# A change to a kernel

A Trainium2 kernel in raw Bass. Each change is traced through the code before it is run; then its result is given, and at the end why.

## The inputs

From the reference program:

~~~python
D_MODEL = 1024
BATCH = 1
SEQ = 256
DEPTH = 1
HEAD_DIM = 128
HEADS_PER_GROUP = 4
DILATED_GROUPS = ((128, 1), (512, 4), (2048, 16))
N_GROUPS = 3
N_ATTN_HEADS = N_GROUPS * HEADS_PER_GROUP
ATTN_QKV_WIDTH = N_ATTN_HEADS * HEAD_DIM
ATTN_OUT_WIDTH = HEADS_PER_GROUP * HEAD_DIM
BAND_BLOCK = 128
LRU_WIDTH = D_MODEL
LRU_HEADS = 4
LRU_HEAD_DIM = LRU_WIDTH // LRU_HEADS
CONV_WIDTH = 4
LRU_C = 8.0
D_FF = 2816
REL_BUCKETS = 32
REL_MAX_DISTANCE = 2048
NORM_EPS = 1e-6
N_BRANCHES = 2
W_IN_COLS = 3 * ATTN_QKV_WIDTH + 2 * LRU_WIDTH + N_BRANCHES * D_MODEL
GRID_W = 64
CTX_LEN = 256
MIX_WIDTH = D_MODEL
RWKV_WIDTH = MIX_WIDTH // 2
HEAD_SIZE = 64
RWKV_HEADS = RWKV_WIDTH // HEAD_SIZE
FNET_WIDTH = MIX_WIDTH - RWKV_WIDTH
FNET_GROUPS = 8
FNET_GROUP_W = FNET_WIDTH // FNET_GROUPS
DECAY_LORA = 64
ICLR_LORA = 64
GATE_LORA = 128
N_DIR = 2
SHIFT_WIDTH = 3 * RWKV_WIDTH + N_DIR * (DECAY_LORA + ICLR_LORA + GATE_LORA)
IN_WIDTH = SHIFT_WIDTH + FNET_WIDTH
TOP_K = 4
def setup_inputs(seed=0):
    out = dict(first_inputs(seed))
    for name, value in second_inputs(seed + 1).items():
        if name != "x":
            out[name + "_2"] = value
    return out
def setup_inputs(seed=0):
    import zlib
    import numpy as np
    out = dict(_drawn_inputs(seed))
    spreads = {}
    factors = {'lru_b_x': 8.0,
     'lru_b_a': 8.0,
     'ffn2_norm_post': 3.153,
     'b_ada_2': 3.713,
     'w2_decay_2': 8.0,
     'a0_2': 3.046,
     'a2_iclr_2': 3.723,
     'r_k_2': 6.254,
     'k_k_2': 3.706,
     'k_a_2': 3.397,
     'gn_g_2': 8.0,
     'gn_b_2': 32.005,
     'b_fno_2': 26.88,
     'b_router_2': 26.603,
     'b1_2': 27.597,
     'b2_2': 8.0,
     'ln2_b_2': 2.806,
     'ln1_b_2': 2.717}
    for name, (base, spread) in spreads.items():
        noise = np.random.default_rng([zlib.crc32(name.encode()), seed]).standard_normal(out[name].shape)
        drawn = base * np.exp(spread * noise) if base else spread * noise
        out[name] = __import__('jax').numpy.asarray(drawn.astype(out[name].dtype))
    for name, factor in factors.items():
        out[name] = (out[name] * factor).astype(out[name].dtype)
    return out
~~~

## The kernel

This version passes the check below. Parts that the changes do not touch are left out, as marked.

~~~python
import math
from contextlib import ExitStack
import concourse.bass as bass
from concourse import mybir
import numpy as np
F32 = mybir.dt.float32
I32 = mybir.dt.int32
U32 = mybir.dt.uint32
ALU = mybir.AluOpType
ACT = mybir.ActivationFunctionType
AX = mybir.AxisListType.X
P = 128
D = 1024
KD = D // P
S = 256
# ... lines 16 to 20 left out
NHD = NG * HG
DILATION = (1, 4, 16)
BAND = 128
EXT = 384
LH = 8
NEG = -1.0e30
CH = 64
HN = 64
RH = 8
RW = RH * HN
NE = 32
TOPK = 4
BS = 128
NBIG = 4
HALF = 64
MC = 16
CHUNK = 2048
RING = 8
SLOT = 3072
# ... lines 40 to 57 left out
def ffn_slot(tag, j):
    return N_FFN1 + j if tag == "f1" else N_FFN2 + j + min(j, ADA)
IN2_TILES = (3, 3, 3, 3, 2, 2, 2, 2)
def expert_blocks():
# ... lines 62 to 68 stand in the diff
BLOCKS = expert_blocks()
NBLK = len(BLOCKS)
CAPACITY = [HALF] * 2 + [BS] * NBIG + [HALF] * (NE - 2 - NBIG)
assert sorted(r for b in BLOCKS for r in b) == list(range(NE))
W1_AT, W2_AT, MTOT = [], [], 0
for _s in range(NBLK + 1):
    if _s < NBLK:
        W1_AT.append(MTOT)
        MTOT += KD * len(BLOCKS[_s])
    if _s:
        W2_AT.append(MTOT)
# ... lines 80 to 86 stand in the diff
        if s < NBLK:
            for k in range(KD):
                for a in range(len(BLOCKS[s])):
                    used[w1_chunk(s, k, a)] = len(used) + 1
        if s:
# ... lines 92 to 98 stand in the diff
            landings[n] = landed_in[n % MC]
    return used, landings
USED_AT, LANDINGS = chunk_tables()
def shape_constants():
# ... lines 103 to 107 left out
    cols["ident"] = np.eye(P)
# ... lines 109 to 111 left out
        before = (r < c) if d == 0 else (r > c)
# ... lines 113 to 117 left out
        before = (ic < jc) if d == 0 else (ic > jc)
        cols[f"pair{d}"] = np.concatenate([before, before | (ic == jc)], 1)
        after = (ic > jc) if d == 0 else (ic < jc)
# ... lines 121 to 128 left out
    blk = lambda m: np.block([[m, z], [z, m]])
# ... lines 130 to 132 left out
    for tt in range(TT):
# ... lines 134 to 143 left out
    cols["expert"] = np.tile(e, 4)[:, None]
    cols["own"] = (np.arange(P) % NE)[:, None] == np.arange(2)[None]
    cols["room"] = np.tile(BS - np.array(CAPACITY)[None], (P, 1))
    names, at = {}, 0
# ... lines 148 to 166 left out
CONST_AT, CONST_BLOB = shape_constants()
# ... lines 168 to 177 left out
    COL_AT[_name] = _n
    _n += _rows
NCOLS = _n
assert NCOLS <= 2 * P
# ... lines 182 to 192 stand in the diff
              ("sel0", 1), ("perm", 1), ("xs0", 4), ("cnt", 1), ("GT", 1), ("rkT", 1), ("sorted", 1), ("b2g", 1), ("acc0", 2)),
    "dve_2": (("att_max", 8), ("xc", 8), ("log_a", 8), ("gw", 1)),
    "dve_3": (("att_prob", 8),),
    "dve_4": (("attnT", 4),),
# ... lines 197 to 209 left out
def build(nc, x, out):
    with ExitStack() as ctx:
# ... lines 212 to 218 left out
        def up(name):
            shared, base = EVENT.get(name, (name, 0))
            counted[name] = counted.get(name, 0) + 1
            if shared != name:
                counted[shared] = counted.get(shared, 0) + 1
                assert counted[shared] == base + counted[name], name
            return sems(name), 1
        def at(name, n):
            return sems(name), n + EVENT.get(name, (name, 0))[1]
# ... lines 228 to 231 left out
        AW = 21900
# ... lines 233 to 237 left out
        arena = sb("arena", [P, AW])
        ps = ctx.enter_context(nc.psum_tensor("ps", [P, 8, 512], F32))
        shear = nc.dram_tensor("shear", [NHD, P, EXT], F32, kind="Internal")
        def k_(name, lo=0, n=None, rows=P):
            pos, w = CONST_AT[name]
            return const[0:rows, pos + lo:pos + lo + (w if n is None else n)]
        ident = k_("ident")
        def col(name, i=0, n=1):
            return cols[:, COL_AT[name] + i:COL_AT[name] + i + n]
        def area(base, sizes, start=0, limit=None):
            res, pos = [], start
            for shape in sizes:
                n = int(np.prod(shape[1:]))
                v = base[0:shape[0], pos:pos + n]
                if len(shape) == 3:
                    v = v.rearrange("p (a b) -> p a b", b=shape[2])
                elif len(shape) == 4:
                    v = v.rearrange("p (a b c) -> p a b c", b=shape[2], c=shape[3])
                res.append(v)
                pos += n
            assert limit is None or pos <= limit, (pos, limit)
            return res
# ... lines 260 to 264 left out
        bias, = area(arena, [[P, NHD, S]], AW - 3072, AW)
        hot, maskb, ext, table_sb = area(arena, [[32, NG * EXT], [P, NG * EXT], [P, NHD, EXT], [32, NHD]], pos, AW - 3072)
        rows, = area(arena, [[P, 2, P]], pos + 2 * NG * EXT + NHD * EXT + NHD, AW - 3072)
        qT, kT, v, prob, probT = area(arena, [[P, NHD, S], [P, NHD, S], [P, TT, NHD * P], [P, 2, 1152], [P, 1152]], 3072 + 1024, AW - 3072)
        attnT, = area(arena, [[P, HG, S]], 3072, 4096)
        xr, yg, gates, xc, la, lb, lt = area(
            arena, [[P, LH, S + 3], [P, LH, S], [P, 16, S], [P, LH, S], [P, LH, S], [P, LH, S], [P, LH, S]], 4096, AW)
        EARLY = 5
        xr_early, = area(arena, [[P, EARLY, S + 3]], 16768, AW - 3072)
        xrs = [xr_early[:, j, :] if j < EARLY else xr[:, j, :] for j in range(LH)]
        merged = uT
        pT, fT = area(arena, [[P, 16, 2 * S], [P, 4, S]], 0, AW)
        catT, rw, state = area(arena, [[P, 8, S], [P, TT, RW], [P, 2, RH // 2, HN]], 9216)
        hT2, = area(arena, [[P, KD, 2 * S]], 9216)
# ... lines 279 to 287 stand in the diff
            ringf, [[P, 6, RW], [P, 8, RW], [P, RW], [P, RW], [P, RW], [P, RW], [P, RW], [P, RW], [P, HP, P], [P, HP, P],
                    [P, 2 * RH, HN], [P, RH, HN], [P, RH, 2 * HN], [P, 2 * HP, HN], [P, 2 * HP, HN], [P, RW], [P, RW], [P, 2, RW], [P, RW]],
            0, RING * SLOT)
        pairs_of = [[P, 2, HP, P], [P, 2, RH, HN], [P, 2, RH, HN], [P, 2, RH, HN], [P, 2, RW], [P, 2, RW]]
        AR, MbT, MkT, TI, AXs, BK = zip(area(ringf, pairs_of, 17408, RING * SLOT), area(arena, pairs_of, 0, 12 * 2 * S))
        kd = [kd0, kds]
        y1s = kds
        gt = [fT.rearrange("p a b -> p (a b)")[:, 0:RW], fT.rearrange("p a b -> p (a b)")[:, RW:2 * RW],
              shifted[:, 0, :], shifted[:, 1, :]]
        XCS, spec, wbd = area(ringf, [[P, TT, 4, 2 * P], [P, 4, S], [P, 4, P]], 3072, 7168)
        rowb, gated2 = area(arena, [[P, 2, D], [P, D]], 6144, 9216)
        h2T, = area(arena, [[P, KD, S]], 0)
        wr, brb, b2s, b1q, ln1g, ln1b = area(arena, [[P, KD, NE], [P, NE], [NE, D], [P, 512], [P, D], [P, D]], 13312, 17408)
        (acc, rk, gw, mask, lg, top, idxf, ek, idx, cnt, ids, perm, rks, gws, GT, rkT, keys, ccol, rank) = area(
            arena, [[P, TT, D], [P, TT, NE], [P, TT, NE],
                    [P, TT, NE], [P, TT, NE], [P, TT, 8], [P, TT, 8], [P, TT, 4], [P, TT, 8], [1, NE + 1], [1, NE],
                    [P, NE], [P, TT, NE], [P, TT, NE], [NE, S], [NE, S], [P, NE], [P, 1], [P, 1]], 17408, 20576)
# ... lines 305 to 309 left out
        xsT, actT = area(const, [[P, KD, BS], [P, KD, BS]], CONST_AT["cum_exc0"][0], CONST_AT["earlier"][0])
        selT, eq = area(arena, [[P, 3, S], [P, TT, 4, NE]], 12288, 13312)
        sel, selg, mask4, rke, gwe, pcol = area(arena, [[P, TT, BS], [P, TT, BS], [P, TT, 4 * NE], [P, TT], [P, TT], [P, 1]], 20640, 21664)
        rows_dram = nc.dram_tensor("gate_rows", [2, D], F32, kind="Internal")
        def banks(b, n=1):
            return ps[:, b:b + n, :].rearrange("p a b -> p (a b)")
# ... lines 316 to 352 left out
        def landed(e, n):
            e.wait_ge(*at(f"w_landed{n % RING}", landed_at[n]))
        def send(e, n):
# ... lines 356 to 358 left out
            if n >= RING:
                e.wait_ge(*at("w_used", n - RING + 1))
            for dst, src in loads[n]:
                e.dma_start(dst, src).then_inc(sems(f"w_landed{n % RING}"), 16)
# ... lines 363 to 372 left out
        def square_act(a, tag, nh, src, total, event):
            if len(squared) >= 2:
                a.wait_ge(*squared[-2])
            a.activation(unread[nh * (1 + (tag == "p2"))], src, ACT.Square, scale=1.0 / 32, accum_out=total).then_inc(*up(event))
# ... lines 377 to 392 left out
        def pre_scale_dve(d, tag, tt):
# ... lines 394 to 397 left out
            d.tensor_scalar(diag[:, tt, :], ident, r, None, ALU.mult).then_inc(*up("diag"))
# ... lines 399 to 427 left out
        def post_root_act(a, tag, tt, factor):
            a.wait_ge(*at("post_ms", nth(POSTS, tag, TT, tt + 1)))
            a.activation(stat[:, 6 + tt:7 + tt], stat[:, 4 + tt:5 + tt], ACT.Sqrt, scale=factor ** -2).then_inc(*up("post_root"))
# ... lines 431 to 536 left out
        def proj_pe(pe, tag, n, tiles, i0, freed, kt=KD, src=None, width=S, lo=0, bank=lambda i: i % 4):
            landed(pe, n)
            src = uT if src is None else src
# ... lines 540 to 569 left out
        def setup_pe(pe):
            pe.wait_ge(*at("row0_in", 16))
            pe.wait_ge(*at("const_in", 16))
            pe.transpose(ps[:, 7, 0:8], rows[0:8, 0, :], k_("ident", 0, 8, 8)).then_inc(*up("cols_tp"))
        def setup_end_pe(pe):
# ... lines 575 to 577 left out
            pe.transpose(ps[:, 2, P:P + ROWS_B], rows[0:ROWS_B, 1, :], k_("ident", 0, ROWS_B, ROWS_B)).then_inc(*up("cols_tp"))
# ... lines 579 to 602 left out
        def setup_pool(p):
# ... lines 604 to 607 left out
            src = bass.AP(shear, P - 1, [[EXT - 1, P], [P * EXT, NHD], [1, S]])
            p.dma_start(bias[:, :, :], src).then_inc(sems("bias_in"), 16)
# ... lines 610 to 630 left out
        def qkv_out(e, copy, parity):
            e.wait_ge(*at("ext_out", 16 * NHD))
            for t in QK:
                if t[1] % 2 == parity:
                    tile_done(e, "qk", t)
                    dst = qT if t[1] < NHD else kT
                    copy(dst[:, t[1] % NHD, :], ps[:, t[1] % 4, 0:S]).then_inc(*up(f"qk_out{parity}"))
# ... lines 638 to 643 left out
        SPAN = [(0, NG * P), (NG * P, NG * S)]
# ... lines 645 to 698 left out
        def attn_dve(d):
            early_dve(d, 0)
            d.wait_ge(*at("bias_in", 16))
            for i in range(HG + 1):
                if i < HG:
                    for qt in range(TT):
                        lo, w = SPAN[qt]
# ... lines 706 to 720 left out
                if i:
                    for qt in range(TT):
                        c = 8 + 8 * ((i - 1) % 2) + 4 * qt
                        lo, w = SPAN[qt]
# ... lines 725 to 733 left out
        def attn_act(a):
            for i in range(HG + 1):
                if i < HG:
                    for qt in range(TT):
                        c = 8 + 8 * (i % 2) + 4 * qt
                        lo, w = SPAN[qt]
                        p_ = prob[:, i % 2, lo:lo + w]
                        a.wait_ge(*at("att_max", 2 * i + qt + 1))
                        a.activation(p_, p_, ACT.Exp, bias=stat[:, c:c + 1], accum_out=stat[:, c + 1:c + 2]).then_inc(*up("att_exp"))
                        a.wait_ge(*now("att_exp"))
                if i:
                    for qt in range(TT):
                        lo, w = SPAN[qt]
# ... lines 747 to 749 left out
                        a.activation(probT[:, lo:lo + w], banks(3 + qt, 1 + qt)[:, 0:w], ACT.Copy).then_inc(*up("att_pT"))
# ... lines 751 to 801 left out
        def out_pe(pe, n0, src, ready=lambda k: None):
# ... lines 803 to 893 left out
        def softplus_act(a):
# ... lines 895 to 897 left out
            a.activation(z, z, ACT.Exp, scale=-1.0).then_inc(*up("sp_exp"))
            a.wait_ge(*now("sp_exp"))
        def rec_act(a):
# ... lines 901 to 909 left out
            for t in LRU_G:
                tile_done(a, "lru", t)
                dst = lb if t[1] < LH else la
                a.activation(dst[:, t[1] % LH, :], ps[:, lru_bank(t[1]), 0:S], ACT.Sigmoid,
                                        bias=col("lru_b_x" if t[1] < LH else "lru_b_a", t[1] % LH)).then_inc(*up("lru_gate"))
            for j in range(LH):
                a.wait_ge(*at("log_a", j + 1))
                a.wait_ge(*at("lru_gx", j + 1))
                a.activation(lb[:, j, :], la[:, j, :], ACT.Tanh, scale=-1.0).then_inc(*up("lru_tanh"))
            for j in range(LH):
                a.activation(xc[:, j, :], la[:, j, :], ACT.Exp, scale=2.0).then_inc(*up("lru_square"))
# ... lines 921 to 927 left out
        def ln_dve(d, nth_ln, src, dst, gain, shift, s0=32):
            n = len(src)
            mv, rs = stat[:, s0:s0 + 2 * n], stat[:, s0 + 2 * n:s0 + 3 * n]
            part = stat[:, s0 + 3 * n:s0 + 3 * n + 12]
            for i in range(n):
                for half in range(2):
                    d.bn_stats(part[:, 6 * half:6 * half + 6], src[i][:, half * 512:(half + 1) * 512]).then_inc(*up("dve_own"))
                    d.wait_ge(*now("dve_own"))
                d.bn_aggr(mv[:, 2 * i:2 * i + 2], part).then_inc(*up("dve_own"))
# ... lines 937 to 942 left out
            for i in range(n):
                d.tensor_scalar(dst[i], src[i], mv[:, 2 * i:2 * i + 1], rs[:, i:i + 1], ALU.subtract, ALU.mult).then_inc(*up("dve_own"))
                d.wait_ge(*now("dve_own"))
                d.tensor_tensor(dst[i], dst[i], gain, ALU.mult).then_inc(*up("dve_own"))
# ... lines 947 to 1012 left out
        def ctx_act(a, q):
            a.wait_ge(*at("ctx_tp", q + 1))
            a.wait_ge(*at("fold", 4))
            for i in range(2):
                k = 2 * q + i
                a.activation(hT2[:, k, 0:S], ps[:, 3, i * S:(i + 1) * S], ACT.Identity, bias=fold[:, 1, 1, k:k + 1],
                             scale=fold[:, 1, 0, k:k + 1]).then_inc(*up("hT2_ctx"))
        def ctx_dve(d):
            d.wait_ge(*at("ctx_in", 16))
            mv, rs, part = stat[:, 8:12], stat[:, 12:14], stat[:, 14:38]
# ... lines 1023 to 1047 left out
                d.tensor_scalar_add(modT[:, t:t + 8, 0:m], modT[:, t:t + 8, 0:m], 1.0).then_inc(*up("modT"))
# ... lines 1049 to 1053 left out
                d.tensor_tensor(fold[:, m, 1, :], fold[:, m, 1, :], modT[:, 0:8, m], ALU.add).then_inc(*up("fold"))
# ... lines 1055 to 1057 left out
            d.tensor_tensor(fold1[:, 1, :], fold1[:, 1, :], modT[:, 24:32, 0], ALU.add).then_inc(*up("fold1"))
# ... lines 1059 to 1067 left out
        def lat_var_dve(d, tt):
            part, mv = stat[:, 14 + 12 * tt:26 + 12 * tt], stat[:, 38 + 2 * tt:40 + 2 * tt]
# ... lines 1070 to 1086 left out
        def lat_out_act(a, tt, ks):
            for k in ks:
                if k % 4 == 0:
                    a.wait_ge(*at("hT2_tp", 2 * tt + k // 4 + 1))
                a.activation(hT2[:, k, S + tt * P:S + (tt + 1) * P], ps[:, 2 * tt + k // 4, k % 4 * P:(k % 4 + 1) * P], ACT.Identity,
                             bias=fold[:, 0, 1, k:k + 1], scale=fold[:, 0, 0, k:k + 1]).then_inc(*up("hT2_act"))
# ... lines 1093 to 1115 left out
        def in2_pe(pe):
# ... lines 1117 to 1125 left out
            for s, tiles in enumerate(IN2_TILES):
# ... lines 1127 to 1129 left out
                for c in range(tiles):
                    lo = 0 if both(i) else S
# ... lines 1132 to 1146 left out
        def in2_shift_act(a):
            a.wait_ge(*at("cmu", 3))
            for t in IN2:
# ... lines 1150 to 1159 left out
                lo = 0 if both(i) else S
# ... lines 1161 to 1263 left out
        def halves(b, lo, n=HP * HN):
# ... lines 1265 to 1292 left out
        def section_act(a, sec):
            nb = SPREAD[sec]
            for g, (i, what) in enumerate(GROUPS[sec]):
                if what != 1:
                    a.wait_ge(*at("tok_tp", 4 * sec + g + 1))
                    dst = gt[i] if what == "g" else tokv(sec, i, what)
# ... lines 1299 to 1308 left out
        def unit_keys_dve(d, sec, tl):
            d.wait_ge(*at("tok_k", 2 * sec + tl + 1))
            kk = tokv(sec, tl, 3)
            d.tensor_tensor(kk, tokv(sec, tl, 1), kkb, ALU.mult).then_inc(*up("dve_own"))
# ... lines 1313 to 1331 left out
        def decay_pe(pe, v):
# ... lines 1333 to 1338 left out
            elif v:
                pe.wait_ge(*at("fno", 4))
            pe.matmul(ps[:, b0, :], pT[dl, 12, c0:c0 + P], w2d[dl, :], start=True, stop=True).then_inc(*up("wl"))
            pe.matmul(ps[:, b1, :], pT[dl, 13, c0:c0 + P], a2i[dl, :], start=True, stop=True).then_inc(*up("al"))
# ... lines 1343 to 1358 left out
        def turn_pe(pe, v, names):
            row = {"A": (2, AXs[v % 2][:, 0, :], "A"), "B": (3, Bt, "R" if lat(v) else "K"), "K": (0, Kt, "P"), "R": (1, Rt, "C")}
            for name in names:
                b, src, read = row[name]
# ... lines 1363 to 1500 left out
        def w_out2(k):
            lo = k * D if k < 2 else 5120 + (k - 2) * D
# ... lines 1503 to 1588 left out
        def decay_act(a, v):
            a.wait_ge(*at("wl_sum", v + 1))
            a.activation(sgm, sgm, ACT.Tanh, scale=0.5).then_inc(*up("sg"))
            a.wait_ge(*at("al_sum", v + 1))
            a.activation(av, av, ACT.Tanh, scale=0.5).then_inc(*up("rate"))
        def sums_act(a, v):
            dr, q = VISITS[v][1], v % 2
            a.wait_ge(*at("cums", 4 * v + 1))
            a.activation(AXs[q][:, 0, :], ps[:, 2, :], ACT.Exp, bias=k_(f"base{dr}", 0, 1)).then_inc(*up("ex"))
            a.wait_ge(*at("cums", 4 * v + 2))
            a.activation(Kt, ps[:, 3, :], ACT.Exp, bias=k_(f"base{dr}", 2, 1), scale=-1.0).then_inc(*up("ex"))
        def sums_end_act(a, v):
            dr, q = VISITS[v][1], v % 2
            if lat(v):
                a.activation(Rt, ps[:, 3, :], ACT.Exp, bias=k_(f"base{dr}", 1, 1)).then_inc(*up("ex"))
            a.wait_ge(*at("cums", 4 * v + 3))
            a.activation(BK[q][:, 1, :], ps[:, 0, :], ACT.Exp, bias=k_(f"base{dr}", 3, 1)).then_inc(*up("ex"))
            a.wait_ge(*at("cums", 4 * v + 4))
            a.activation(pcs[q], ps[:, 1, 0:2 * HP].rearrange("p (q c) -> p q c", c=2), ACT.Exp, bias=k_("base_all")).then_inc(*up("ex"))
        def turn_act(a, v, names):
            q = v % 2
            col_ = {"A": (2, AR[q][:, 0, :, :]), "B": (3, BT), "K": (0, KT), "R": (1, AR[q][:, 1, :, :])}
            for name in names:
                b, dst = col_[name]
                a.wait_ge(*at("row_tp", nth_row(v, name)))
                a.activation(dst, ps[:, b, :].rearrange("p (q n) -> p q n", n=P), ACT.Copy).then_inc(*up("col"))
        def known_act(a, v):
            a.wait_ge(*at("X_mm", v + 1))
            a.activation(AXs[v % 2][:, 1, :], ps[:, 2, :], ACT.Copy).then_inc(*up("X"))
        def level_act(a, v, l):
            for g in range(2):
                a.wait_ge(*at("Z_mm", 2 * (NL * v + l) + g + 1))
                a.activation(Zs[:, HP * g:HP * (g + 1), :], ps[:, 4 + g, 0:HP * HN].rearrange("p (q n) -> p q n", n=HN), ACT.Copy).then_inc(*up("Z"))
        def solve_act(a, v):
            for g in range(2):
                a.wait_ge(*at("WU_mm", 2 * v + g + 1))
                a.activation(WU[:, HP * g:HP * (g + 1), :], ps[:, g, :].rearrange("p (q n) -> p q n", n=P), ACT.Copy).then_inc(*up("WU"))
        def step_act(a, v, i):
# ... lines 1627 to 1631 left out
            a.activation(state[:, dr, :, :], ps[:, 2 + c, HP * HN:2 * HP * HN].rearrange("p (q n) -> p q n", n=HN), ACT.Copy).then_inc(*up("S"))
# ... lines 1633 to 1695 left out
        def decay_dve(d, v):
# ... lines 1697 to 1699 left out
            d.tensor_tensor(sgm, ps[:, b0, :], w0b[:, dr, :], ALU.add).then_inc(*up("wl_sum"))
            d.wait_ge(*at("al", v + 1))
            d.tensor_tensor(av, ps[:, b1, :], a0b[:, dr, :], ALU.add).then_inc(*up("al_sum"))
        def rates_dve(d, v):
            sec, dr, tl = VISITS[v]
            d.wait_ge(*at("rate", v + 1))
            d.scalar_tensor_tensor(kd[v % 2], av, -1.0, kab, ALU.add, ALU.mult).then_inc(*up("dve_own"))
# ... lines 1707 to 1779 left out
        def bonus_dve(d, v):
# ... lines 1781 to 1785 left out
            d.tensor_tensor(o, o, rkb[:, dr, :], ALU.mult).then_inc(*up("rk"))
# ... lines 1787 to 1808 left out
        def output_ahead_dve(d, v):
            sec, dr, tl = VISITS[v]
            tt, o, g = d.tensor_tensor, bonus[:, v % 2, :], y1s
            tt(g, gngb, gt[v - 4], ALU.mult).then_inc(*up("dve_own"))
            tt(o, o, gnbb, ALU.add).then_inc(*up("dve_own"))
# ... lines 1814 to 1829 left out
        def norm_dve(d, v):
# ... lines 1831 to 1837 left out
            tt(y0, y0, gngb, ALU.mult).then_inc(*up("y_norm"))
        def output_dve(d, v):
# ... lines 1840 to 1842 left out
            tt(y0, y0, gnbb, ALU.add).then_inc(*up("dve_own"))
# ... lines 1844 to 1853 left out
        def rwkv_dve(d):
            d.tensor_scalar_mul(kab, kab, 0.5).then_inc(*up("dve_own"))
# ... lines 1856 to 1921 left out
        def load_moe(e):
            def get(dst, src, name="moe_const"):
                e.dma_start(dst, src).then_inc(sems(name), 16)
# ... lines 1925 to 1947 left out
        def mid_pe(pe):
# ... lines 1949 to 1951 left out
            for tt in (1, 0):
# ... lines 1953 to 1957 left out
                for t in range(4):
                    ins = tr(ps[:, 3 - tt, t * P:(t + 1) * P], rw[:, tt, t * P:(t + 1) * P], ident)
                ins.then_inc(*up(f"rw_tp{tt}"))
                pe.wait_ge(*at("catT", 2 - tt))
# ... lines 1962 to 1965 left out
            pe.wait_ge(*at("moe_const", MOE_CONST))
            for tt in (1, 0):
                pe.wait_ge(*at("xhat", 2 - tt))
                for kh in range(2):
# ... lines 1970 to 1975 stand in the diff
                    else:
                        pe.wait_ge(*(at("h2T0", k + 1) if k < 4 else at("h2T0d", k - 3)))
                    ins = mm(ps[:, 7, tt * NE:(tt + 1) * NE], h2T[:, k, tt * P:(tt + 1) * P], wr[:, k, :], start=(k == 0), stop=(k == KD - 1))
                ins.then_inc(*up(f"logits{tt}"))
            bias_up_pe(pe, [k_("own", r, 1) for r in BLOCKS[0]])
# ... lines 1981 to 1986 left out
            pe.wait_ge(*at("mask4", 1))
# ... lines 1988 to 1993 left out
            mm(ps[0:1, 4, 0:NE], k_("expert", 0, 1, NE), perm[0:NE, :], start=True, stop=True)
            mm(ps[0:1, 4, NE:2 * NE], ccol[0:NE, :], perm[0:NE, :], start=True, stop=True).then_inc(*up("ids_mm"))
            pe.wait_ge(*at("gw", 1))
            for tt in range(TT):
                tr(ps[0:NE, 5, tt * P:(tt + 1) * P], gw[:, tt, :], ident)
            for tt in range(TT):
                ins = tr(ps[0:NE, 5, S + tt * P:S + (tt + 1) * P], rk[:, tt, :], ident)
            ins.then_inc(*up("turned"))
        def sorted_pe(pe):
            mm = pe.matmul
            pe.wait_ge(*at("cnt", 1))
            pe.wait_ge(*at("rkT", 1))
            for tt in range(TT):
# ... lines 2007 to 2016 stand in the diff
                a.wait_ge(*at(f"rw_tp{tt}", 1))
# ... lines 2018 to 2023 stand in the diff
                    if k % 4 == 0:
                        a.wait_ge(*at(f"h2_tp{tt}", k // 4 + 1))
                    folded_act(a, h2T[:, k, tt * P:(tt + 1) * P], ps[:, 2 * (1 - tt) + k // 4, k % 4 * P:(k % 4 + 1) * P], k).then_inc(*up(f"h2T{tt}"))
            a.wait_ge(*at("top", 1))
            for tt in range(TT):
                act(ek[:, tt, :], ek[:, tt, :], ACT.Exp).then_inc(*up("ek"))
            a.wait_ge(*at("mask", 1))
            act(mask4.rearrange("p t (r e) -> p t r e", e=NE), mask.unsqueeze(2).to_broadcast([P, TT, 4, NE]), ACT.Copy).then_inc(*up("mask4"))
        def residual_dve(d, tt):
            stt, c = d.scalar_tensor_tensor, 12 * tt
            part, mv = stat[:, c:c + 12], stat[:, 24 + 2 * tt:26 + 2 * tt]
            d.wait_ge(*at(f"gate_in0", 16))
            for nh in range(2):
# ... lines 2037 to 2041 left out
                d.bn_stats(part[:, 6 * nh:6 * nh + 6], h[:, tt, half(nh)]).then_inc(*up("dve_own"))
            d.wait_ge(*now("dve_own"))
            d.bn_aggr(mv, part).then_inc(*up("dve_own"))
# ... lines 2045 to 2052 left out
        def mid_dve(d):
# ... lines 2054 to 2058 left out
            d.wait_ge(*at("h2_tp0", 2))
            for k in range(4, 8):
                folded_dve(d, h2T[:, k, 0:P], ps[:, 3, k % 4 * P:(k % 4 + 1) * P], k).then_inc(*up("h2T0d"))
# ... lines 2062 to 2064 left out
            d.wait_ge(*at("logits1", 1))
            d.wait_ge(*at("logits0", 1))
# ... lines 2067 to 2073 left out
            tt_(ek, top[:, :, 0:TOPK], top[:, :, 0:1].to_broadcast([P, TT, TOPK]), ALU.subtract).then_inc(*up("top"))
# ... lines 2075 to 2086 left out
            d.wait_ge(*at("ek", TT))
            d.tensor_reduce(es, ek, AX, ALU.add).then_inc(*up("dve_own"))
# ... lines 2089 to 2091 left out
            tt_(ek, ek, es.unsqueeze(2).to_broadcast([P, TT, TOPK]), ALU.mult).then_inc(*up("dve_own"))
            d.wait_ge(*now("dve_own"))
            tt_(eq, eq, ek.unsqueeze(3).to_broadcast(every), ALU.mult).then_inc(*up("dve_own"))
# ... lines 2095 to 2098 left out
            select(d, 0, rk, gw, 1).then_inc(sems("sel"), 1)
# ... lines 2100 to 2104 left out
            d.wait_ge(*now("dve_own"))
            ts(keys, keys, rank, None, ALU.is_gt).then_inc(*up("dve_own"))
            d.wait_ge(*now("dve_own"))
            d.tensor_reduce(rank, keys, AX, ALU.add).then_inc(*up("dve_own"))
# ... lines 2109 to 2116 stand in the diff
            d.tensor_reduce(stat[0:1, 61:62], keys[0:1, :], AX, ALU.max).then_inc(*up("dve_own"))
            d.wait_ge(*now("dve_own"))
            d.tensor_copy(ids[0:1, :], ps[0:1, 4, 0:NE])
            d.tensor_copy(cnt[0:1, NE:NE + 1], stat[0:1, 61:62])
# ... lines 2121 to 2127 left out
            d.wait_ge(*now("dve_own"))
            d.wait_ge(*now("sorted"))
            d.wait_ge(*at("gate_in1", 16))
            tt_(b2s, b2s, rowb[0:NE, 1, :], ALU.mult).then_inc(*up("b2g"))
# ... lines 2132 to 2147 stand in the diff
        def moe_sync(e, turns):
            expert = {0: slice(0, 1), 1: slice(1, 2)}
            def room(n):
                if n < 2:
                    pass
                elif n < 8:
                    e.wait_ge(*at("v_end", 4))
                elif n < 14:
                    e.wait_ge(*at("out2_0", 2))
                elif n < MC:
                    e.wait_ge(*at("xhat", 2))
                else:
                    e.wait_ge(*at("m_used", USED_AT[n - MC]))
            for s in range(NBLK + 1):
                if s < NBLK:
                    blk = BLOCKS[s]
                    if s == 1:
                        e.wait_ge(*at("cnt", 1))
# ... lines 2166 to 2176 stand in the diff
                        for a, r in enumerate(blk):
                            n = W2_AT[s - 1] + c * len(blk) + a
                            room(n)
                            w2_load(e, n, expert[r], c)
# ... lines 2181 to 2188 stand in the diff
        def moe_landed(pe, n):
            pe.wait_ge(landing(n)[0], landed_times(n))
        def more_landed(pe, n, turn):
            last = max(m for m in range(MTOT) if m % MC == n and m in LANDINGS)
            pe.wait_ge(landing(n)[0], turn * 16 + (landed_times(last) + 16))
# ... lines 2194 to 2200 stand in the diff
                ins = pe.transpose(ps[:, 4, tt * P:(tt + 1) * P], selg[:, tt, :], ident)
            ins.then_inc(sems("sel_tp"), 1)
        def bias_up_pe(pe, columns):
            w = P // len(columns)
            for q in range(4):
                rows_ = slice(q * NE, (q + 1) * NE)
                for a, c in enumerate(columns):
                    pe.matmul(ps[a * w:(a + 1) * w, q, :], c[rows_, :].to_broadcast([NE, w]), b1q[rows_, :], start=True, stop=False)
        def up_pe(pe, w, k, chunks):
            for q in range(4):
                for a in range(w):
                    n = P // w
                    ins = pe.matmul(ps[a * n:(a + 1) * n, q, :], xsT[:, k, a * n:(a + 1) * n], chunk(chunks[a])[:, q * 512:(q + 1) * 512],
# ... lines 2214 to 2216 left out
        def down_pe(pe, w, c, at_):
            for j in range(2):
                for nh in range(2):
                    for a in range(w):
                        n = P // w
                        lo = j * D + nh * 512
# ... lines 2223 to 2251 left out
        def moe_pe(pe, turns):
            def fetch(s):
                pe.wait_ge(*at("sel", s + 1))
# ... lines 2255 to 2261 left out
            def first(s):
                w = len(BLOCKS[s])
                if s:
                    pe.wait_ge(*at("xs", s + 1))
                    pe.wait_ge(*at("lin", s))
                    bias_up_pe(pe, [perm[:, r:r + 1] for r in BLOCKS[s]])
                for k in range(KD):
                    if s == 0 and k == 0:
                        pe.wait_ge(*at("xs", 1))
                    elif s == 0 and k == 4:
                        pe.wait_ge(*at("xs0", 4))
# ... lines 2273 to 2279 stand in the diff
                w = len(BLOCKS[s])
                pe.wait_ge(*at("actT", s + 1))
                if s + 2 < NBLK:
# ... lines 2283 to 2285 left out
                for c in range(KD // 2):
                    for a in range(w):
                        moe_landed(pe, W2_AT[s] + c * w + a)
# ... lines 2289 to 2319 left out
            def more(i, b, n):
                pe.wait_ge(*at("sel", n + (NBLK + 1)))
                select_tp_pe(pe)
                gather_pe(pe)
                pe.wait_ge(*at("xs", n + (NBLK + 1)))
# ... lines 2325 to 2331 stand in the diff
                pe.wait_ge(*at("act", n + (NBLK + 1)))
                act_tp_pe(pe)
                pe.wait_ge(*at("actT", n + (NBLK + 1)))
                for c in range(KD // 2):
                    more_landed(pe, KD + c, n)
# ... lines 2337 to 2344 left out
        def moe_act(a, turns):
            act = a.activation
            xs_bank = banks(6, 2).rearrange("p (k n) -> p k n", k=KD)
            def fetch(to):
# ... lines 2349 to 2357 stand in the diff
            for s in range(NBLK + 1):
                if s + 1 < NBLK:
                    a.wait_ge(*at("sel_tp", s + 2))
                    fetch((s + 1) % 3)
                if s < NBLK:
                    a.wait_ge(*at("glu", s + 1))
                    act(sig, glu, ACT.Sigmoid, scale=1.702).then_inc(sems("sig"), 1)
# ... lines 2365 to 2367 left out
                if s < NBLK:
                    a.wait_ge(*at("act_tp", s + 1))
                    act(actT[:, :, :], xs_bank, ACT.Copy).then_inc(sems("actT"), 1)
            most = most_tokens(a)
            def more(i, b, n):
# ... lines 2373 to 2377 left out
                act(sig, glu, ACT.Sigmoid, scale=1.702).then_inc(sems("sig"), 1)
                a.wait_ge(*at("act_tp", n + (NBLK + 1)))
                act(actT[:, :, :], xs_bank, ACT.Copy).then_inc(sems("actT"), 1)
            moe_more(a, turns, most, more)
        def select(d, s, ranks, gates_, part):
            w = len(BLOCKS[s])
            n = P // w
            lo, hi = BLOCKS[s][0], BLOCKS[s][-1] + 1
            shape = [P, TT, w, n]
            to = (sel, selg)[part].rearrange("p t (a n) -> p t a n", a=w)
# ... lines 2388 to 2391 left out
        def select_both(d, s):
            select(d, s, rks, gws, 0).then_inc(*up("dve_own"))
            d.wait_ge(*now("dve_own"))
            select(d, s, rks, gws, 1).then_inc(sems("sel"), 1)
        def moe_dve(d, turns):
# ... lines 2397 to 2411 left out
            def add(tt):
                tt_(acc[:, tt, :], acc[:, tt, :], banks(4 + 2 * tt, 2), ALU.add).then_inc(sems("acc"), 1)
            mv, rs, part = stat[:, 32:36], stat[:, 36:38], stat[:, 38:62]
# ... lines 2415 to 2425 left out
            for s in range(NBLK + 1):
                if s < NBLK:
                    d.wait_ge(*at("m_used", W1_AT[s] + KD * len(BLOCKS[s])))
                    hidden(s + 1)
                if s:
                    if s == NBLK:
                        most = most_tokens(d)
                        tt_(rks[:, :, :], rks[:, :, :], k_("room").unsqueeze(1).to_broadcast([P, TT, NE]), ALU.add).then_inc(sems("shifted"), 1)
                        d.wait_ge(*at("shifted", 1))
                    d.wait_ge(*at("m_used", W2_AT[s - 1] + KD // 2 * len(BLOCKS[s - 1])))
# ... lines 2436 to 2458 left out
            def more(i, b, n):
# ... lines 2460 to 2467 left out
                ins.then_inc(sems("sel"), 1)
# ... lines 2469 to 2524 left out
        def load_rows(e, which, name_in):
            for name, n in which:
                at_ = COL_AT[name]
                src = x[name]
                if len(src.shape) == 3:
                    src = src.rearrange("a b c -> (a b c)")
                elif len(src.shape) == 2:
                    src = src.rearrange("a b -> (a b)")
                e.dma_start(rows[at_ % P:at_ % P + n, at_ // P, :], src.rearrange("(r c) -> r c", c=P)).then_inc(sems(name_in), 16)
# ... lines 2534 to 2548 left out
        def _(a):
            a.dma_start(ident, x["const"][:, 0:P]).then_inc(sems("const_in"), 16)
# ... lines 2551 to 2638 left out
    arrays.update(const=CONST_BLOB, hot=BIAS_HOT, mask=BIAS_MASK)
# ... lines 2640 to 2645 left out
~~~

## The check

Each version is built for the chip and then run in the instruction-level simulator with its race detector on. The run must end, and the outputs must be finite and agree with the reference within bounds. A version can fail by a data race, a semaphore race, a deadlock, NaN or inf, wrong values, a read of memory that it has not written, or a refusal by the build. The simulator fills memory that was never written with NaN and refuses most reads of bytes that still belong to an earlier tile.

## Change 1, to the kernel above

~~~diff
--- before.py
+++ after.py
@@ -62,7 +62,7 @@
     singles = [(2 + i,) for i in range(NBIG)]
     pairs = [(r, r + 1) for r in range(2 + NBIG, NE, 2)]
     res, pairs = [], [(0, 1)] + pairs
-    for kind in "222122122212212222":
+    for kind in "222122212212221222":
         res.append((singles if kind == "1" else pairs).pop(0))
     assert not singles and not pairs
     return res
@@ -80,7 +80,7 @@
         MTOT += KD // 2 * len(BLOCKS[_s - 1])
 def w1_chunk(s, k, a):
     w = len(BLOCKS[s])
-    return W1_AT[s] + k * w + a
+    return W1_AT[s] + 2 * (k // 2 * w + a) + k % 2
 def chunk_tables():
     used, landings, landed_in = {}, {}, [0] * MC
     for s in range(NBLK + 1):
@@ -92,7 +92,7 @@
             for i in range(KD // 2 * len(BLOCKS[s - 1])):
                 used[W2_AT[s - 1] + i] = len(used) + 1
     for s in range(NBLK + 1):
-        pieces = [W1_AT[s] + i for i in range(0, KD * len(BLOCKS[s]), 1)] if s < NBLK else []
+        pieces = [W1_AT[s] + i for i in range(0, KD * len(BLOCKS[s]), 2)] if s < NBLK else []
         pieces += [W2_AT[s - 1] + i for i in range(KD // 2 * len(BLOCKS[s - 1]))] if s else []
         for n in pieces:
             landed_in[n % MC] += 1
@@ -182,11 +182,11 @@
 SHARED = {
     "pe_1": (("cols_tp", 2), ("ext_mm", 12), ("qk", 16), ("v", 4), ("att_scores", 8), ("lru", 14), ("rec2", 9),
              ("attb", 6), ("recb", 5), ("ctx_tp", 4), ("gate_tp", 1), ("hT2_tp", 4), ("in2", 12), ("xcs_mm", 8), ("spec_mm", 4), ("fno_mm", 4),
-             ("rw_tp1", 1), ("out2_1", 2), ("rw_tp0", 1), ("out2_0", 2), ("h2_tp1", 2), ("logits1", 1), ("h2_tp0", 2), ("logits0", 1),
+             ("rw_tp1", 1), ("out2_1", 2), ("rw_tp0", 1), ("out2_0", 2), ("h2_tp1", 2), ("fold_mm", 1), ("logits1", 1), ("h2_tp0", 2), ("logits0", 1),
              ("ranks_mm", 1), ("totals_mm", 1), ("ids_mm", 1), ("turned", 1), ("sorted_mm", 1)),
     "act_1": (("sp_exp", 1), ("qk_out0", 12), ("v_out0", 4), ("att_exp", 8), ("gate_out", 10), ("lru_gate", 16),
               ("lru_tanh", 8), ("lru_square", 8), ("lru_sqrt", 1), ("gate_out2", 14), ("cs", 2), ("hT2_ctx", 8), ("hT2_act", 12), ("p_read", 20), ("lora", 2), ("xcs", 8), ("spec", 4),
-              ("fno", 4), ("catT", 2), ("h2T1", 8), ("h2T0", 4), ("ek", 2), ("mask4", 1)),
+              ("fno", 4), ("catT", 2), ("h2T1", 8), ("fold_pairs", 1), ("h2T0", 4), ("ek", 2), ("mask4", 1)),
     "dve_1": (("cols", 3), ("ext", 12), ("qk_out1", 12), ("v_out1", 4), ("att_scored", 8), ("decay8", 1),
               ("lru_gx", 8), ("lru_ratio", 8), ("recT", 1), ("att_merged", 8), ("rec_merged", 8),
               ("modT", 2), ("fold", 4), ("gate_rows", 1), ("hT2", 4), ("cmu", 3), ("x0", 2), ("lat_shift", 16), ("xhat", 2), ("h2T0d", 4), ("top", 1), ("mask", 1), ("ranked", 1),
@@ -279,9 +279,9 @@
         ln0g, ln0b = area(arena, [[P, D], [P, D]], 6400)
         ctxt = xn
         gate8, = area(arena, [[KD, 2, P]], 8448, 9216)
-        w2d, a2i, g2g, w0b, a0b, kkb, kab, gngb, gnbb, rkb, modT, cs, cmu, shifted, fold, fold1 = area(
+        w2d, a2i, g2g, w0b, a0b, kkb, kab, gngb, gnbb, rkb, modT, cs, cmu, shifted, fold, fold1, fold_pairs = area(
             arena, [[P, RW], [P, RW], [P, 2, RW], [P, 2, RW], [P, 2, RW], [P, RW], [P, RW], [P, RW], [P, RW],
-                    [P, 2, RW], [P, 48, 2], [P, 8, 2], [P, 3, 16], [P, 2, 2 * S], [P, 2, 2, 8], [P, 2, 8]], 13312, AW)
+                    [P, 2, RW], [P, 48, 2], [P, 8, 2], [P, 3, 16], [P, 2, 2 * S], [P, 2, 2, 8], [P, 2, 8], [P, 2, 8]], 13312, AW)
         ringf = ring[:, :, :].rearrange("p a b -> p (a b)")
         HP = RH // 2
         (tok_c, tok_l, sgm, av, kd0, Rt, Kt, Bt, BT, KT, ME, Zs, WU, FTs, dec, y0, y1, bonus, kds) = area(
@@ -1970,6 +1970,8 @@
                     for k in range(4 * kh, 4 * kh + 4):
                         ins = tr(ps[:, 2 * (1 - tt) + kh, k % 4 * P:(k % 4 + 1) * P], h[:, tt, k * P:(k + 1) * P], ident)
                     ins.then_inc(*up(f"h2_tp{tt}"))
+                if tt:
+                    fold_pairs_pe(pe)
                 for k in range(KD):
                     if tt:
                         pe.wait_ge(*at("h2T1", k + 1))
@@ -2007,10 +2009,17 @@
                 mm(ps[:, 4, tt * NE:(tt + 1) * NE], rkT[:, tt * P:(tt + 1) * P], perm[0:NE, :], start=True, stop=True)
                 ins = mm(ps[:, 4, (2 + tt) * NE:(3 + tt) * NE], GT[:, tt * P:(tt + 1) * P], perm[0:NE, :], start=True, stop=True)
             ins.then_inc(*up("sorted_mm"))
-        def folded_act(a, dst, src, k):
-            return a.activation(dst, src, ACT.Identity, bias=fold1[:, 1, k:k + 1], scale=fold1[:, 0, k:k + 1])
-        def folded_dve(d, dst, src, k):
-            return d.tensor_scalar(dst, src, fold1[:, 0, k:k + 1], fold1[:, 1, k:k + 1], ALU.mult, ALU.add)
+        def folded_act(a, dst, src, k, fold_=fold1):
+            return a.activation(dst, src, ACT.Identity, bias=fold_[:, 1, k:k + 1], scale=fold_[:, 0, k:k + 1])
+        def folded_dve(d, dst, src, k, fold_=fold1):
+            return d.tensor_scalar(dst, src, fold_[:, 0, k:k + 1], fold_[:, 1, k:k + 1], ALU.mult, ALU.add)
+        def fold_pairs_pe(pe):
+            for j in range(2):
+                to = ps[:, 7, 64:80].rearrange("p (i c j) -> p i c j", c=4, j=2)[:, :, :, j]
+                for part in range(2):
+                    rows_ = slice(part * HALF, (part + 1) * HALF)
+                    ins = pe.matmul(to[rows_], ident[:, j:P:2], fold1[:, :, part:KD:2], start=True, stop=True)
+            ins.then_inc(*up("fold_mm"))
         def mid_act(a):
             act = a.activation
             for tt in (1, 0):
@@ -2018,6 +2027,9 @@
                 act(catT[:, 0:4, tt * P:(tt + 1) * P], ps[:, 3 - tt, :].rearrange("p (a b) -> p a b", b=P), ACT.Copy).then_inc(*up("catT"))
             a.wait_ge(*at("fold1", 1))
             for tt in (1, 0):
+                if tt == 0:
+                    a.wait_ge(*at("fold_mm", 1))
+                    act(fold_pairs.rearrange("p a b -> p (a b)"), ps[:, 7, 64:80], ACT.Copy).then_inc(*up("fold_pairs"))
                 a.wait_ge(*at("ln_var", 2 - tt))
                 act(stat[:, 30 + tt:31 + tt], stat[:, 28 + tt:29 + tt], ACT.Sqrt).then_inc(*up("ln_root"))
                 for k in range(8 if tt else 4):
@@ -2109,8 +2121,9 @@
             d.wait_ge(*now("dve_own"))
             ts(perm, count, rank, None, ALU.is_equal).then_inc(*up("perm"))
             d.wait_ge(*at("gathered", 1))
+            d.wait_ge(*at("fold_pairs", 1))
             for k in range(4, 8):
-                folded_dve(d, xsT[:, k, :], banks(6, 2)[:, k * BS:(k + 1) * BS], k).then_inc(*up("xs0"))
+                folded_dve(d, xsT[:, k, :], banks(6, 2)[:, k * BS:(k + 1) * BS], k, fold_pairs).then_inc(*up("xs0"))
             d.wait_ge(*at("ids_mm", 1))
             tt_(keys[0:1, :], ps[0:1, 4, NE:2 * NE], k_("room", 0, NE, 1), ALU.add).then_inc(*up("dve_own"))
             d.wait_ge(*now("dve_own"))
@@ -2132,16 +2145,24 @@
         HOME = ([ringf[:, i * CHUNK:(i + 1) * CHUNK] for i in range(RING * SLOT // CHUNK)]
                 + [arena[:, lo:lo + CHUNK] for lo in (2048, 4096, 8192, 10240)])
         PLACE = (10, 11, 8, 9, 6, 7, 12, 13, 0, 1, 2, 3, 4, 5, 14, 15)
-        def chunk(n):
-            return HOME[PLACE[n % MC]]
+        def wide_chunk(n):
+            i = PLACE[n % MC]
+            assert n % 2 == 0 and PLACE[n % MC + 1] == i + 1
+            if i < RING * SLOT // CHUNK:
+                return ringf[:, i * CHUNK:(i + 2) * CHUNK]
+            lo = 2048 if i == 12 else 8192
+            return arena[:, lo:lo + 2 * CHUNK]
+        def chunk(n, pieces=1):
+            return wide_chunk(n) if pieces == 2 else HOME[PLACE[n % MC]]
         def landing(n):
             r = n % MC
             return sems(f"w_landed{r}" if r < RING else f"m_landed{r}"), 16
         def landed_times(n):
             r = n % MC
             return LANDINGS[n] * 16 + (per_slot[r] if r < RING else 0)
-        def w1_load(e, n, expert, k):
-            e.dma_start(chunk(n), x["w1_2"][0, expert, k * P:(k + 1) * P, :].rearrange("a p n -> p (a n)")).then_inc(*landing(n))
+        def w1_load(e, n, expert, c):
+            e.dma_start(chunk(n, 2).rearrange("p (j n) -> p j n", j=2),
+                        x["w1_2"][0, expert, 2 * c * P:2 * (c + 1) * P, :].rearrange("a (p j) n -> p (a j) n", j=2)).then_inc(*landing(n))
         def w2_load(e, n, expert, c):
             e.dma_start(chunk(n).rearrange("p (j n) -> p j n", j=2),
                         x["w2_2"][0, expert, 2 * c * P:2 * (c + 1) * P, :].rearrange("a (p j) n -> p (a j) n", j=2)).then_inc(*landing(n))
@@ -2166,11 +2187,11 @@
                     if s:
                         for r in blk:
                             expert[r] = bass.ds(e.value_load(ids[0:1, r:r + 1], min_val=0, max_val=NE - 1), 1)
-                    for k in range(KD):
+                    for c in range(KD // 2):
                         for a, r in enumerate(blk):
-                            n = W1_AT[s] + k * len(blk) + a
-                            room(n)
-                            w1_load(e, n, expert[r], k)
+                            n = W1_AT[s] + 2 * (c * len(blk) + a)
+                            room(n + 1)
+                            w1_load(e, n, expert[r], c)
                 if s:
                     blk = BLOCKS[s - 1]
                     for c in range(KD // 2):
@@ -2181,8 +2202,8 @@
             def more(i, b, n):
                 e.wait_ge(*at("m_used", n + MTOT))
                 one = bass.ds(e.value_load(ids[0:1, bass.ds(i, 1)], min_val=0, max_val=NE - 1), 1)
-                for k in range(KD):
-                    w1_load(e, k, one, k)
+                for c in range(KD // 2):
+                    w1_load(e, 2 * c, one, c)
                 for c in range(KD // 2):
                     w2_load(e, KD + c, one, c)
             moe_more(e, turns, most_tokens(e), more)
@@ -2194,7 +2215,7 @@
         def gather_pe(pe):
             for k in range(KD):
                 for tt in range(TT):
-                    ins = pe.matmul(banks(6, 2)[:, k * BS:(k + 1) * BS], h[:, tt, k * P:(k + 1) * P], sel[:, tt, :], start=(tt == 0), stop=(tt == 1))
+                    ins = pe.matmul(banks(6, 2)[:, k * BS:(k + 1) * BS], h[:, tt, k // 2 * 2 * P + k % 2:(k // 2 + 1) * 2 * P:2], sel[:, tt, :], start=(tt == 0), stop=(tt == 1))
             ins.then_inc(sems("gathered"), 1)
         def select_tp_pe(pe):
             for tt in range(TT):
@@ -2273,7 +2294,8 @@
                         sorted_pe(pe)
                     chunks = [w1_chunk(s, k, a) for a in range(w)]
                     for n in chunks:
-                        moe_landed(pe, n)
+                        if k % 2 == 0:
+                            moe_landed(pe, n)
                     for ins in up_pe(pe, w, k, chunks):
                         ins.then_inc(*up("m_used"))
             def second(s):
@@ -2325,7 +2347,8 @@
                 pe.wait_ge(*at("selT", n + (NBLK + 1)))
                 bias_up_pe(pe, [pcol])
                 for k in range(KD):
-                    more_landed(pe, k, n)
+                    if k % 2 == 0:
+                        more_landed(pe, k, n)
                     for ins in up_pe(pe, 1, k, [k]):
                         if k == KD - 1:
                             ins.then_inc(sems("more_up"), 1)
@@ -2349,9 +2372,10 @@
                 act(selT[:, to, :], ps[:, 4, 0:S], ACT.Copy).then_inc(sems("selT"), 1)
             def gathered_in(ks):
                 for k in ks:
-                    ins = folded_act(a, xsT[:, k, :], xs_bank[:, k, :], k)
+                    ins = folded_act(a, xsT[:, k, :], xs_bank[:, k, :], k, fold_pairs)
                 ins.then_inc(sems("xs"), 1)
             a.wait_ge(*at("gathered", 1))
+            a.wait_ge(*at("fold_pairs", 1))
             gathered_in(range(4))
             a.wait_ge(*at("sel_tp", 1))
             fetch(0)
~~~

### Trace

1. Hunks in order.
- `expert_blocks`: the kind string is reordered.
- `w1_chunk`: W1 chunks are numbered in pairs. `chunk_tables`: W1 landings are counted only at even chunks.
- `SHARED`: `fold_mm` joins pe_1 and `fold_pairs` joins act_1.
- Area: `fold_pairs` [P,2,8] is added in the arena.
- `mid_pe`: `fold_pairs_pe` is called at tt=1 and writes `ps[:, 7, 64:80]`. `mid_act`: that region is copied to `fold_pairs`.
- `mid_dve` and `gathered_in` use `fold_pairs`.
- `wide_chunk`, `w1_load`, `moe_sync` and `more`: two chunks go in one DMA.
- `gather_pe`: h is read with step 2.
- `first` and `more` on PE: landing waits stay only at even k.

2. Kind string. "222122212212221222" has 18 characters, with ones at positions 3, 7, 10 and 14. That is 4 singles and 14 pairs. The lists hold NBIG=4 singles and 1+13 pairs, so both are empty at the assert. MTOT = 12*32 = 384, a multiple of 16.

3. Are wide slots adjacent? For even n, PLACE gives (10,11), (8,9), (6,7), (12,13), (0,1), (2,3), (4,5), (14,15). HOME 12 and 13 start at 2048 and 4096; HOME 14 and 15 start at 8192 and 10240. The ring end is 12*2048 = 24576 = 8*3072. Every W1_AT is a sum of multiples of 4, hence even. The asserts hold.

4. Does a load overwrite a chunk still in use? For w=2, use order is chunk 0, 2, 1, 3, with USED values 1, 2, 3, 4. `room(n + 1)` waits for the odd member, which is used later than the even one. First trip: `room(1)` passes. n=2 and n=6 take `v_end`, n=8 and n=12 take `out2_0`, and n=14 takes `xhat` 2. All boundaries (2, 8, 14, 16) are even, so each half has the condition it had before. A middle load at n=16 waits for USED_AT[1]=3, whose chunks 0 and 2 landed long before, so no cycle arises. `room(n)` for a W2 load guards just its own half.

5. Are the landing counts right? An even W1 chunk adds 16 once, and `LANDINGS` steps by 2 to match. Odd residues are counted only through W2. PE reads k=1 after the k=0 wait on the same DMA. In `more`, the residues waited on are 0, 2, 4, 6 and 8..11, each loaded once per turn. `max(m ...)` is the last landing because index order is load order. The counts agree.

6. Data layout. `"a (p j) n -> p (a j) n"` turns [1,256,2048] into [128,2,2048], matching the destination. Partition p of half j holds row 256c+2p+j. `gather_pe` takes columns 256(k//2)+k%2 with step 2, which is 128 columns; k=7 covers 769..1023. Rows and xsT features agree.

7. Fold values. For p<64 the feature 256c+2p+j lies in fold1 column 2c, row 2p+j. For p>=64 it lies in column 2c+1, row 2(p-64)+j. The matmul `ident[:, j:P:2]` against `fold1[:, :, part:KD:2]` gives exactly that in rows `part*64`. Position i*8+2c+j equals i*8+k. Each output is [64,2,4], starting at partition 0 or 64. Nothing accumulates, so four `start=True` in one bank lose nothing: per the Trainium skill's PSUM page, only bits are cleared. Values are right.

8. Space. The area sizes are 7168+96+16+48+1024+32+16 = 8400 words, so `fold_pairs` sits at 21712..21728, below AW=21900. The `sel` area ends near 21413, below its limit 21664. Lines 305 to 309 are left out.

9. Who orders `fold1` before the PE read? PE has waited `xhat` 1, a later DVE event. ACT waits on `fold1` by name. The DVE lines between are partly left out; DVE is a FIFO engine with many own waits, so no failure is shown here.

10. Counters. PE order is h2_tp1, fold_mm, logits1, and ACT order is h2T1, fold_pairs, h2T0. Both match the places in `SHARED`. Readers of `fold_pairs`: DVE waits `at("fold_pairs", 1)`, and ACT waits before `gathered_in`. Later turns come after those.

11. Who touches bank 7 while ACT copies columns 64:80? PE issues `fold_pairs_pe`, then for k = 0..7 waits `h2T1` k+1 and writes `ps[:, 7, 32:64]`. ACT issues its eight h2T1 activations, then waits `fold_mm` 1, which was raised before logits1 began, and reads `ps[:, 7, 64:80]`. Take k=7: the eighth h2T1 increment releases the PE matmul. The same completion lets ACT go on to its copy. PE does not wait for `fold_pairs`, and ACT does not wait for `logits1`. The matmul write and the ACT read are therefore unordered and start at about the same moment.

12. Does the column difference save it? The Trainium skill's PSUM page says that a TensorE write and a ScalarE read on one bank and quadrant at once raise a collision even at disjoint columns, and may give the reader wrong data. Both accesses here cover all four quadrants. Bytes are disjoint, so only a bank-granular check sees it. The printed code elsewhere keeps such pairs apart: DVE waits for both `logits1` and `logits0` before going on to `top`, and the h2T reads are counted per bank.

13. Is logits0 also exposed? It waits on `h2T0`, and those activations follow the copy on ACT; its k=4..7 matmuls come after the k=0..3 waits. The shared act_1 value for h2T0 also includes `fold_pairs`. That part is ordered, leaving only logits1.

14. Weighing. Indices, layout, counts and space all hold. The one fault found is the unordered ACT read of bank 7 against the PE logits1 writes. It is likely on ordinary timing, since one increment releases both. The forecast is a PSUM bank conflict, with doubt because the bytes themselves do not overlap.

Verdict before the run: it fails with a data race (chance of passing: 42 in 100).

### Result

The version failed with a data race.

~~~text
PsumBankConflict: PSUM bank conflict (core 0): Activation READ(ps) and the earlier PE WRITE(ps) both use PSUM bank 7, partitions 0-31, and nothing orders them: the earlier instruction is PE instruction #5472 and engine Activation is only synchronized with PE instructions through #5471.
Prior Instruction I-12867 :  PE Matmult wait:S[act_1]>=145 out=[dt.float32@ps_set+3616:[[4096, 128], [1, 32]]] in=[dt.float32@arena_set+13312:[[21900, 128], [1, 32]], dt.float32@arena_set+128:[[21900, 128], [1, 128]]] start_tensor_calc=True stop_tensor_calc=False tile_size=(128, 128) tile_position=(0, 0) 
Current Instruction I-3289 : ACT Activation wait:S[pe_1]>=122 out=[dt.float32@arena_set+21712:[[21900, 128], [1, 16]]] in=[dt.float32@ps_set+3648:[[4096, 128], [1, 16]], 0, 1, 0] func=ActivationFunctionType.Copy  update:S[act_1]++1
~~~

## Trying a fix

Step 11 found this: PE #5472 is the first `logits1` matmul, writing bank 7 from column 32, while the copy, reading from column 64, waits only for `pe_1` 122, `fold_mm`, through #5471. Waiting for `logits1` instead orders every such write first; step 13 covers `logits0`.

~~~diff
--- before.py
+++ after.py
@@ -2029,5 +2029,5 @@
             for tt in (1, 0):
                 if tt == 0:
-                    a.wait_ge(*at("fold_mm", 1))
+                    a.wait_ge(*at("logits1", 1))
                     act(fold_pairs.rearrange("p a b -> p (a b)"), ps[:, 7, 64:80], ACT.Copy).then_inc(*up("fold_pairs"))
                 a.wait_ge(*at("ln_var", 2 - tt))
~~~

The copy now follows all eight tt=1 matmuls, and `fold_mm` is earlier in PE order. No cycle appears: `logits1` needs only `h2T1` events already issued by ACT. `logits0` waits for `h2T0`, whose `act_1` value includes `fold_pairs`. Its counts stay unchanged. Clearing written-bits keeps the data at columns 64:80. Remaining risk is a hidden second fault, likely at the new arena words or the wide loads. Chance of passing: 80 in 100.

The patched version passed the check.

The run confirms that waiting for `logits1` closes the conflict and exposes no second fault; the patched version was not run on a chip. It is a cure: the copy follows every matmul it could meet. It gives up overlap of the copy, and the ACT work behind it, with those matmuls. A PE wait for `fold_pairs` before them would also order the pair. "needs only `h2T1` events" is false: PE also waits for `moe_const` and `xhat` first.

## Why change 1 failed

The deciding rule, in the message and the Trainium skill's PSUM page, is one bank and quadrant. That page reports a TensorE write against a ScalarE read as a collision even at disjoint columns, and says that colliding readers mostly get wrong data. The copy can therefore read wrong values on a chip if the two overlap in time (not run). Before the change, the printed lines of `mid_act` read nothing from bank 7 here.

The trace in hindsight. The forecast was right. Steps 11 and 12 decided it: disjoint columns are no defence.

Step 14 is false in "one increment releases both", and step 11 leans the same way in "The same completion lets ACT go on to its copy". In the failing version ACT's copy waits for `fold_mm` and its own queue order, while the matmuls wait for `h2T1` counts. Step 11 took k=7; the message names the k=0 matmul, though all eight are unordered with the copy.

The recounts hold: 21712 for `fold_pairs`, 384 for MTOT, 21413 for the `sel` area. Steps 8 and 9 leaned on left-out lines. The patched version keeps the wide loads, strides and `fold1` read, and it passes, so the simulator accepts them.

To carry over. When a change borrows spare columns of a PSUM bank for a temporary, check that each access to it is ordered against every access that another engine makes to that bank and quadrant, reads included and whatever the columns. A wait on the temporary's own matmul does not cover the matmuls issued after it.
